# A change to a kernel

A Trainium2 kernel in raw Bass. Each change is traced through the code before it is run; then its result is given, and at the end why.

## The inputs

From the reference program:

~~~python
D_MODEL = 1024
BATCH = 1
SEQ = 512
DEPTH = 2
CHUNK = 64
HEAD_DIM = 64
ATT_HEADS = 6
ATT_WIDTH = ATT_HEADS * HEAD_DIM
ATT_LEFT_CHUNKS = 8
ATT_BAND = (ATT_LEFT_CHUNKS + 1) * CHUNK
REL_CLIP = 128
CONV_WIDTH = D_MODEL // 4
CONV_KERNEL = 31
RET_HEADS = 6
RET_WIDTH = RET_HEADS * HEAD_DIM
D_MIX = ATT_WIDTH + CONV_WIDTH + RET_WIDTH
D_IN = 3 * ATT_WIDTH + 2 * CONV_WIDTH + 4 * RET_WIDTH
SPLITS = (ATT_WIDTH, 2 * ATT_WIDTH, 3 * ATT_WIDTH,
          3 * ATT_WIDTH + 2 * CONV_WIDTH,
          3 * ATT_WIDTH + 2 * CONV_WIDTH + RET_WIDTH,
          3 * ATT_WIDTH + 2 * CONV_WIDTH + 2 * RET_WIDTH,
          3 * ATT_WIDTH + 2 * CONV_WIDTH + 3 * RET_WIDTH)
D_FF = 4 * D_MODEL
ROPE_BASE = 10000.0
EPS = 1e-6
NEG_INF = -1e30
MLA_HEADS = 6
MLA_NOPE = 64
MLA_ROPE = 32
MLA_V = 64
MLA_Q_LORA = 256
MLA_KV_LORA = 128
NSA_HEADS = 6
NSA_KV_HEADS = 2
NSA_GROUP = NSA_HEADS // NSA_KV_HEADS
NSA_BRANCHES = 3
CMP_LEN = 32
CMP_STRIDE = 16
CMP_HIDDEN = 128
def setup_inputs(seed=0):
    out = dict(first_inputs(seed))
    for name, value in second_inputs(seed + 1).items():
        if name != "x":
            out[name + "_2"] = value
    return out
def setup_inputs(seed=0):
    import zlib
    import numpy as np
    out = dict(_drawn_inputs(seed))
    spreads = {}
    factors = {'norm_mlp_pre': 2.995,
     'norm_mlp_post': 3.146,
     'conv_ln_g': 3.345,
     'conv_ln_b': 3.552,
     'ffn1_norm_2': 8.0,
     'mix_norm_2': 8.0,
     'mla_q_norm_2': 8.0,
     'mla_kv_norm_2': 8.0,
     'nsa_gate_bias_2': 8.0,
     'nsa_cmp_pos_k_2': 8.0,
     'nsa_cmp_w1_k_2': 3.269,
     'nsa_cmp_w2_k_2': 3.128,
     'nsa_cmp_pos_v_2': 14.96,
     'ffn2_norm_2': 8.0,
     'final_norm_2': 8.167}
    for name, (base, spread) in spreads.items():
        noise = np.random.default_rng([zlib.crc32(name.encode()), seed]).standard_normal(out[name].shape)
        drawn = base * np.exp(spread * noise) if base else spread * noise
        out[name] = __import__('jax').numpy.asarray(drawn.astype(out[name].dtype))
    for name, factor in factors.items():
        out[name] = (out[name] * factor).astype(out[name].dtype)
    return out
~~~

## The kernel

This version passes the check below. Parts that the changes do not touch are left out, as marked.

~~~python
from contextlib import ExitStack
import numpy as np
import concourse.bass as bass
from concourse import mybir
F32 = mybir.dt.float32
F32R = mybir.dt.float32r
BF16 = mybir.dt.bfloat16
ALU = mybir.AluOpType
ACT = mybir.ActivationFunctionType
AXX = mybir.AxisListType.X
P = 128
D = 1024
S = 512
KT = D // P
QT = S // P
LAYERS = 2
# ... lines 17 to 23 left out
HD = 64
EXP_LAG, TURN_LAG, PV_LAG = 1, 2, 3
# ... lines 26 to 28 left out
D_IN, FF1, HEADS1 = 3200, 4096, 6
T1 = FF1 // P
TAPS, CONV = 31, 256
BIAS_ROW = 640
D_IN2, FF2 = 2354, 2816
T2 = FF2 // P
# ... lines 35 to 42 stand in the diff
A_D = ((A_Q, A_K), (A_Q + 512, A_K + 512))
A_H = (MIX + 6 * 512, A_RQ + 512)
F_AT = 3072
YW = 544
G_WORDS = MIX + 8 * 512
# ... lines 48 to 59 left out
OUT_AT = 4096
MASK_AT = 6144
MASKS = 5
# ... lines 63 to 69 stand in the diff
A_FIRST = (0, 0)
A1_POST, A1_MLP, A1_MPOST, A1_NEXT = (8, 8, 0), (16, 9), (24, 17, 5), (32, 18)
A2_MIX, A2_Q, A2_KV, A2_MLP, A2_NEXT = (8, 8), (16, 16), (18, 18), (19, 19, 0), (27, 20)
# ... lines 73 to 79 left out
def constants():
    f = np.float32
    p = np.arange(P)
    c = np.zeros((P, C_WORDS), f)
    c[:, C_IDENT:C_IDENT + P] = np.eye(P)
    c[:, C_ONES:C_ONES + P] = 1.0
    c[:, C_BLK:C_BLK + P] = (p[:, None] // HD == p[None, :] // HD) / HD
# ... lines 87 to 96 stand in the diff
    masks[:, 0:P] = np.eye(P)
    masks[:, P:2 * P] = np.where(k > q, NEG, 0)
    masks[:, 2 * P:3 * P] = np.where(k // 64 > q // 64, NEG, 0)
    blk = np.arange(32)[None, None, :]
    tok = (p[:, None] + P * np.arange(QT)[None, :])[:, :, None]
    masks[:, 4 * P:] = np.where(q >= k, NEG, 0)
    masks[:, 3 * P:4 * P] = np.where(16 * blk + 31 > tok, NEG, 0).reshape(P, P)
    pos = np.arange(S, dtype=f)
    t1 = np.zeros((P, 4096), f)
    log_g = np.log1p(-(2.0 ** (-5.0 - np.arange(HEADS1))))
    diff = (np.arange(S)[None, :] - p[:, None]).astype(np.float64)
    for h in range(HEADS1):
        t1[:, h * S:(h + 1) * S] = np.where(diff >= 0, np.exp(np.maximum(diff, 0) * log_g[h]) * HEAD_SCALE, 0)
# ... lines 110 to 116 stand in the diff
        a = (theta[np.where(first >= 0, first, 0) % half][:, None] * pos[None, :]).astype(f)
        on = (first >= 0)[:, None]
        t2[:, at:at + S] = np.where(on, np.cos(a), 1)
        t2[:, at + S:at + 2 * S] = np.where(on, np.where(first < half, -1, 1)[:, None] * np.sin(a), 0)
    partial(0, np.where(in_head < 16, in_head, -1), 8, P)
    partial(1024, np.where((p >= 64) & (p < 96), p - 64, -1), 16, P)
    t2[96:P, 1024:1536] = t2[64:96, 1536:2048]
    return c, masks, t1, t2
class Count:
    def __init__(self, sem, per, base=0, step=1):
        self.sem, self.per, self.base, self.step, self.k = sem, per, base, step, 0
    def at(self, layer, k):
        return layer * (self.per * self.step) + (self.base + k) * self.step
    def next(self):
        self.k += 1
        return self.sem
    def now(self, layer):
        return self.at(layer, self.k)
# ... lines 135 to 137 left out
class Counts:
    def evac(self, gr):
        return self.evacs[gr["bank"]]
    def emptied(self, layer, gr):
        return self.evac(gr).at(layer, gr["turn"] + 1)
# ... lines 143 to 147 left out
        entries.append(dict(kind="cmp", turn=t, t=t, new=True, done=False))
# ... lines 149 to 166 left out
    for nth, gr in enumerate(groups):
# ... lines 168 to 177 left out
def weave(*lists):
    keyed = [((i + 0.5) / len(steps), n, i, step) for n, steps in enumerate(lists) for i, step in enumerate(steps)]
    return [k[3] for k in sorted(keyed, key=lambda k: k[:3])]
def plan_block1():
    units, groups = [], {}
    def add(name, kind, col, **more):
        units.append(("w_in", col))
        groups[name] = dict(name=name, kind=kind, unit=len(units) - 1, **more)
        return ("g", name)
    def add_turned(name, col, t, at, **more):
        groups[name] = dict(name=name, kind="turn", of=name + "f", tile=MIX + S * at, off=128 * t, pitch=384, frees="act", **more)
        return add(name + "f", "fm", col, frees="act", dst=MIX + S * at)
    def query(t):
        return add(f"q{t}", "fm", 128 * t, frees="act", dst=A_Q + S * t, scale=HEAD_SCALE)
    def qkv(t):
        return ([] if t == 1 else [query(t)]) + [
# ... lines 194 to 204 stand in the diff
        for h in (2 * t, 2 * t + 1):
            j = QT * h + jt
            groups[f"rs{j}"] = dict(name=f"rs{j}", kind="rs", j=j, frees="dve")
        return [("g", f"rs{QT * h + jt}") for h in (2 * t, 2 * t + 1)]
    def heads(t):
        steps = []
        for jt in range(QT):
            steps += score(t, jt)
            if jt:
                steps.append(("r_pv", QT * t + jt - 1))
        return steps + [("r_pv", QT * t + QT - 1), ("r_out", t)]
# ... lines 216 to 220 left out
    n_att = HEADS1 // 2 * QT
    def attend(a, z):
        return [(what, k) for k in range(a, z) for what in ("att", "weigh") if what == "att" or k <= n_att]
    def taps(a, z):
        return [("taps", k, k + 1) for k in range(a, z)]
    def in_order(steps, *names):
        return steps + [("g", n) for n in names]
    steps = qkv(0)
    steps.append(query(1))
    steps += [add(f"cg{t}", "fm", 1408 + 128 * t, frees="act", dst=A_SG + S * t, func="Sigmoid", keep=t == 0) for t in range(2)]
    steps.append(("g", "v0"))
# ... lines 232 to 241 stand in the diff
    order = [groups[s[1]] for s in steps if s[0] == "g"]
    n_in = len(units)
    units += [("w_out", 128 * m) for m in range(KT)] + [("w_up", t) for t in range(T1)] + [("w_down", t) for t in range(T1)]
    return units, order, groups, steps, n_in
def plan_block2():
# ... lines 247 to 251 left out
    groups, steps = {}, []
    def add(name, kind, src, **more):
        if src is not None:
            units.append(src)
            more["unit"] = len(units) - 1
        groups[name] = dict(name=name, kind=kind, **more)
        return ("g", name)
    def add_turned(name, col, at, **more):
        groups[name] = dict(name=name, kind="turn", of=name + "f", tile=at, **more)
        return add(name + "f", "fm", ("w_in", col), frees="act", dst=at)
# ... lines 262 to 274 left out
    for name, at in tiles.items():
        groups[f"sn{name}"] = dict(name=f"sn{name}", kind="swap", of=f"n{name}", tile=at, rows=(0, P), perm="n", tab=0, frees="dve")
# ... lines 277 to 360 left out
def build(nc, x_in, cst, msk, tab1, tab2, scratch, out, w):
    with ExitStack() as ctx:
        def sb(name, shape, dt=F32):
            return ctx.enter_context(nc.sbuf_tensor(name, shape, dt))
        x = sb("x", [P, KT, S])
        hh, hl = sb("hh", [P, KT, S], F32R), sb("hl", [P, KT, S], F32R)
        raw = sb("raw", [P, RING, UNIT])
        whi, wlo = sb("whi", [P, RING, UNIT], F32R), sb("wlo", [P, RING, UNIT], F32R)
        fshi, fslo = sb("fshi", [P, 3, S], F32R), sb("fslo", [P, 3, S], F32R)
        G = sb("G", [P, G_WORDS])
        tab = sb("tab", [P, 4096])
        c_sb = sb("c_sb", [P, C_WORDS])
        m_sb = sb("m_sb", [P, MASKS * P], BF16)
        prm = sb("prm", [P, PRM_WORDS])
# ... lines 375 to 380 stand in the diff
                return tab[rows[0]:rows[1], at - TAB_AT:at - TAB_AT + n]
            return G[rows[0]:rows[1], at:at + n]
        def cs(at, rows=(0, P), n=P):
            return c_sb[rows[0]:rows[1], at:at + n]
        def half(k):
            return (HD * k, HD * k + HD)
        ident, ones, blk, tri, minus = cs(C_IDENT), cs(C_ONES), cs(C_BLK), cs(C_TRI), cs(C_NONES)
        identb, causal, chunked, cmpmask, sticky = (m_sb[:, P * i:P * i + P] for i in range(MASKS))
        sq, rstd, tmp = [g(SCR_SQ), g(SCR_SQ + S)], g(SCR_RSTD), [g(SCR_TMP), g(SCR_TMP + S)]
# ... lines 390 to 401 left out
        for units, order, groups, steps, wo in ((units1, order1, groups1, steps1, wo1), (units2, order2, groups2, steps2, wo2)):
# ... lines 403 to 425 left out
        b1, b2 = blocks
# ... lines 427 to 440 left out
        n1, n_entries = len(att_e), len(entries)
        n_act = sum(e["act"] for e in entries)
        made = {}
        def counts_of(b):
            c = Counts()
            def signal(name, per1, per2, start=0, step=1):
                if name not in made:
                    made[name] = sem(name)
                if b == 0:
                    return Count(made[name], per1, start, step)
                return Count(made[name], per2, start + LAYERS * per1, step)
            c.hi_done = signal("hi_done", b1["n"], b2["n"])
            c.lo_done = signal("lo_done", b1["n"], b2["n"], RING)
            c.group_done = signal("group_done", b1["groups_n"], b2["groups_n"])
# ... lines 455 to 460 stand in the diff
            c.rn_rstd = signal("rn_rstd", 4, 5)
            c.rn_tmp = signal("rn_tmp", 8, 11)
            c.rn_hi = signal("rn_hi", 24, 35)
# ... lines 464 to 533 left out
        rows_zero, gain_in, masks_ready, ident_in, decay_in, rows_in = sem("rows_zero"), sem("gain_in"), sem("masks_ready"), sem("ident_in"), sem("decay_in"), sem("rows_in")
# ... lines 535 to 544 left out
        def pair_tile(at, n, rows=(0, P)):
            return g(at, 2 * S, rows).rearrange("p (e n) -> p e n", e=2)[:, :, 0:n]
        def stick_tile(at, jt):
            n = S - P * jt
# ... lines 549 to 554 stand in the diff
            return g(B_P[e["q"] % P_BUFS] + S * head, n)
        def pt_tile(e):
            return pair_tile(C_PT, S, (0, 32)) if e["kind"] == "cmp" else pair_tile(B_PT[e["q"] % 2], e["n"])
        def turned_banks(e):
# ... lines 559 to 575 left out
        def _(sp):
            sp.dma_start(c_sb[:, C_IDENT:C_BLK], cst[:, C_IDENT:C_BLK]).then_inc(ident_in, 16)
            sp.dma_start(G[0:LAYERS * HEADS1, ROWS_AT:ROWS_AT + 257], w["attn_rel_bias"].rearrange("l h n -> (l h) n")).then_inc(rows_in, 16)
# ... lines 579 to 582 left out
            def load(c, b, l, n, at=None, k=0):
# ... lines 584 to 591 left out
                if kind == "w_early":
                    src = w["w_out_2"][la, :, arg:arg + P].rearrange("a (k p) n -> p (a k) n", p=HD)
                    early8 = slot3(raw, s, 640).rearrange("p (k n) -> p k n", k=5)
                    for j in range(2):
                        sp.dma_start(early8[HD * j:HD * j + HD, 0:3, :], src[:, 6 + 3 * j:9 + 3 * j, :]).then_inc(done, 16)
# ... lines 597 to 609 left out
                elif kind == "w_in2":
                    for j in range(2):
                        c0 = 416 + 64 * arg + 192 * j
                        src = w["w_in_2"][la, :, c0:c0 + HD].rearrange("a (k p) n -> p (a k) n", p=P)
                        sp.dma_start(cols8[:, :, HD * j:HD * j + HD], src).then_inc(done, 16)
# ... lines 615 to 624 left out
                elif kind == "w_ukv":
                    src = w["mla_w_ukv_2"][la, :, :].rearrange("a p (h n) -> p (a h) n", h=MLA_H)
                    for e_ in range(2):
                        sp.dma_start(raw[:, s, 384 * e_:384 * e_ + 384].rearrange("p (h n) -> p h n", h=MLA_H), src[:, :, HD * e_:HD * e_ + HD]).then_inc(done, 16)
# ... lines 629 to 650 left out
            for l in range(LAYERS):
                for n in range(b1["wo"] + b1["n_out"]):
                    load(c1, b1, l, n)
                    if l == 0 and n == 3:
                        sp.dma_start(c_sb[:, C_BLK:C_WORDS], cst[:, C_BLK:C_WORDS]).then_inc(const_in, 16)
# ... lines 656 to 672 left out
        def _(pool):
# ... lines 674 to 678 left out
            rows = LAYERS * HEADS1
            pool.wait_ge(bias_sem, 3)
            pool.dma_start(scratch, G[0:rows, EXT_AT:EXT_AT + BIAS_ROW]).then_inc(scr_dma, 16)
            pool.wait_ge(scr_dma, 16)
            c = c1
            for l in range(LAYERS):
# ... lines 685 to 691 left out
                for t in range(2):
                    src = w["conv_w"][bass.ds(l, 1), :, P * t:P * t + P].rearrange("a k p -> p (a k)")
                    pool.dma_start(prm[:, P1_CW + TAPS * t:P1_CW + TAPS * t + TAPS], src, allow_slow_non_contiguous=True).then_inc(done, 16)
                pool.wait_ge(c.x_ready.sem, c.x_ready.at(l, 0))
                def tables(p):
                    src = bass.AP(tensor=scratch.tensor, offset=(l * HEADS1 + 2 * p) * BIAS_ROW, ap=[[1, P], [BIAS_ROW, 2], [1, S]])
                    pool.dma_start(g(A_H[p % 2], 2 * S).rearrange("p (e n) -> p e n", e=2), src).then_inc(c.h_in[p % 2].sem, 16)
# ... lines 699 to 705 stand in the diff
                        p_ = att_p(j, head, att_e[j]["n"])
                        pool.tensor_scalar(p_, p_, st[:, 4 + head:5 + head], None, ALU.mult).then_inc(c.scaled.sem, 1)
# ... lines 708 to 713 stand in the diff
                else:
                    first_gain(c2, 0, "ffn1_norm_2")
                    pool.dma_start(fin_g[:, :], w["final_norm_2"].rearrange("(k p) -> p k", p=P), allow_slow_non_contiguous=True).then_inc(gain_in, 16)
            c = c2
            pool.wait_ge(c.rn_lo.sem, c.rn_lo.at(0, 0))
            pool.dma_start(tab[:, 0:2048], tab2).then_inc(tab_in, 16)
            for l in range(LAYERS):
# ... lines 721 to 727 left out
                for name, at in (("nsa_cmp_pos_k_2", P2_PK), ("nsa_cmp_pos_v_2", P2_PV)):
                    src = w[name][la, :, :].rearrange("a t d -> d (a t)")
                    for j in range(2):
                        pool.dma_start(prm[HD * j:HD * j + HD, at:at + 32], src, allow_slow_non_contiguous=True).then_inc(done, 16)
                for name, at in (("nsa_cmp_w2_k_2", P2_WK), ("nsa_cmp_w2_v_2", P2_WV)):
                    pool.dma_start(prm[:, at:at + HD], w[name][la, :, :].rearrange("a p n -> (a p) n")).then_inc(done, 16)
                for e in soft_entry:
# ... lines 735 to 738 left out
                    for head in range(2):
# ... lines 740 to 744 left out
                        pool.tensor_scalar(p_, p_, st[:, 4 + head:5 + head], gate, ALU.mult, ALU.mult).then_inc(c.pair_scaled.sem, 1)
# ... lines 746 to 751 left out
        def _(act):
# ... lines 753 to 811 left out
            def attend(c, l, j):
                e = j - EXP_LAG
                if 0 <= e < n1:
                    st, n = stat[:, e % 4, :], att_e[e]["n"]
                    act.wait_ge(c.maxed.sem, c.maxed.at(l, e + 1))
                    for head in HEADS:
                        p_ = att_p(e, head, n)
                        act.activation(p_, p_, ACT.Exp, bias=st[:, head:head + 1], accum_out=st[:, 2 + head:3 + head]).then_inc(c.exped.sem, 1)
                k = j - TURN_LAG
                if 0 <= k < n1 and k % 2:
                    act.wait_ge(c.turned.sem, c.turned.at(l, k + 1))
                    if k >= 2:
                        act.wait_ge(c.pv.sem, c.pv.at(l, k - 1))
                    act.activation(att_pt(k), bank[:, 4:6, 0:att_e[k]["n"]], ACT.Copy).then_inc(c.pt[1].sem, 1)
                k = j - PV_LAG
                if 0 <= k < n1 and att_e[k]["i"] == QT - 1:
                    act.wait_ge(c.pv.sem, c.pv.at(l, k + 1))
                    act.activation(g(MIX + S * att_e[k]["p"]), bank[:, 6, :], ACT.Copy).then_inc(c.o_done.sem, 1)
# ... lines 830 to 845 left out
            def group(c, b, l, gr):
# ... lines 847 to 850 left out
                if kind == "cvar" or kind == "rvar":
                    tiles = [A_SG, A_SG + S] if kind == "cvar" else [A_RQ + S * gr["t"]]
                    to = [A_Y, A_Y + S] if kind == "cvar" else [A_RK + S * gr["t"]]
                    act.wait_ge(c.evac(b["groups"]["cm" if kind == "cvar" else f"lm{gr['t']}"]).sem, c.emptied(l, b["groups"]["cm" if kind == "cvar" else f"lm{gr['t']}"]))
# ... lines 855 to 858 left out
                    act.activation(g(to[0]), bk[:, :], ACT.Ln, scale=1.0 / CONV if kind == "cvar" else 1.0, bias=eps[:, 0:1]).then_inc(evac, 1)
                    act.wait_ge(c.evac(gr).sem, c.emptied(l, gr))
                    act.activation(g(to[0]), g(to[0]), ACT.Exp, scale=-0.5).then_inc(c.ln_rstd.sem, 1)
                    return
                if gr["frees"] != "act" or not gr.get("evac", True):
                    if gr["name"] == "gates":
                        act.wait_ge(c.evac(gr).sem, c.emptied(l, gr))
                        act.activation(g(M_GATE, 72), g(M_GATE, 72), ACT.Sigmoid).then_inc(c.gate.sem, 1)
                        act.preload_act_table_set(LN_SET)
                    return
                act.wait_ge(c.group_done.sem, c.group_done.at(l, gr["done"]))
                if kind == "ukv_k":
# ... lines 871 to 876 stand in the diff
                    act.activation(g(gr["dst"], S, r), bk[r[0]:r[1], :], act_func(gr.get("func")), scale=gr.get("scale", 1.0)).then_inc(evac, 1)
                    if gr.get("func") and not gr.get("keep"):
                        act.preload_act_table_set(LN_SET)
# ... lines 880 to 958 left out
            for l in range(LAYERS):
# ... lines 960 to 963 left out
                if l == 0:
                    act.dma_start(tab[:, :], tab1).then_inc(decay_in, 16)
                act.wait_ge(c.prm_in.sem, c.prm_in.at(l, 7))
                for s in b["steps"][4:]:
# ... lines 968 to 971 left out
                    elif s[0] == "r_out":
                        act.wait_ge(c.r_pv.sem, c.r_pv.at(l, QT * s[1] + QT))
                        act.activation(g(A_RQ + S * s[1]), bank[:, 7, :], ACT.Copy).then_inc(c.r_o.sem, 1)
                    elif s[0] == "conv_out":
                        for t in range(2):
                            act.wait_ge(c.cv_out.sem, c.cv_out.at(l, t + 1))
                            act.activation(g(MIX + S * (3 + t)), g(A_SG + S * t), ACT.Silu, scale=prm[:, P1_LG + t:P1_LG + t + 1],
                                           bias=prm[:, P1_LB + t:P1_LB + t + 1]).then_inc(c.act_step.next(), 1)
# ... lines 980 to 982 left out
                    elif s[0] == "gated":
                        act.preload_act_table_set(SILU_SET)
                        for t in range(3):
                            act.wait_ge(c.evac(b["groups"][f"rg{t}"]).sem, c.emptied(l, b["groups"][f"rg{t}"]))
                        act.activation(g(MIX + S * 5, 3 * S), g(MIX + S * 5, 3 * S), ACT.Silu).then_inc(c.gated.sem, 1)
                    elif s[0] == "r_square":
                        act.wait_ge(c.evac(b["groups"]["lm2"]).sem, c.emptied(l, b["groups"]["lm2"]))
                        act.activation(g(A_RK + S * s[1]), g(A_RQ + S * s[1]), ACT.Square).then_inc(c.ln_sq.sem, 1)
                    elif s[0] == "ln_set":
                        act.preload_act_table_set(LN_SET)
                    elif s[0] == "mix":
# ... lines 994 to 996 left out
                        elif k < 5:
                            act.wait_ge(c.act_step.sem, c.act_step.now(l))
                        else:
                            act.wait_ge(c.ret_out.sem, c.ret_out.at(l, k - 4))
                        act.activation(mix_tiles[0][k], g(MIX + S * k), ACT.Copy).then_inc(c.mix_hi.sem, 1)
# ... lines 1002 to 1061 left out
                            act.wait_ge(c.group_done.sem, c.group_done.at(l, b["groups"][f"c0{k - 2}"]["done"]))
# ... lines 1063 to 1065 left out
                            act.wait_ge(c.evac(b["groups"][f"cq{t}"]).sem, c.emptied(l, b["groups"][f"cq{t}"]))
                            square(c, l, A2_Q, t, g(M_CQ + S * t), narrow)
                    elif s[0] == "sq":
                        act.wait_ge(c.evac(b["groups"]["ckv"]).sem, c.emptied(l, b["groups"]["ckv"]))
# ... lines 1070 to 1107 left out
                            act.wait_ge(c.group_done.sem, c.group_done.at(l, b["groups"]["ckv"]["done"]))
# ... lines 1109 to 1147 left out
        def _(dve):
# ... lines 1149 to 1175 left out
            def add_squares(c, l, at, t):
# ... lines 1177 to 1179 left out
                dve.tensor_tensor(sq[0], sq[0], sq_slot(t), ALU.add).then_inc(c.rn_acc.sem, 1)
            def add_post(c, l, at, t):
                if t < 5:
# ... lines 1183 to 1185 left out
                    dve.tensor_tensor(sq[0], sq[0], post_sq[t], ALU.add).then_inc(c.rn_acc.sem, 1)
# ... lines 1187 to 1189 left out
            def gained_low(c, l, b0, t, gains, nth=None):
                dve.wait_ge(c.rn_hi.sem, c.rn_hi.at(l, b0 + (t if nth is None else nth) + 1))
                dve.scalar_tensor_tensor(out=hl[:, t, :], in0=x[:, t, :], scalar=gains[:, t:t + 1], in1=hh[:, t, :].bitcast(F32),
                                         op0=ALU.mult, op1=ALU.subtract).then_inc(c.rn_lo.sem, 1)
            def mixing_norm(c, b, l, r, r0, gains, n0):
                def scaled(gr):
                    bk = bank[:, gr["bank"], :]
                    dve.wait_ge(c.group_done.sem, c.group_done.at(l, gr["done"]))
                    dve.scalar_tensor_tensor(out=g(gr["dst"]), in0=bk, scalar=gr.get("scale", 1.0), in1=rstd, op0=ALU.mult,
                                             op1=ALU.mult).then_inc(c.evac(gr).sem, 1)
# ... lines 1200 to 1207 left out
            def post_norm(c, l, r, x0, gains, bank0, behind=None):
                def add(t, ahead):
                    dve.wait_ge(c.dve_step.sem, c.dve_step.at(l, c.dve_step.k - ahead))
                    dve.tensor_tensor(x[:, t, :], x[:, t, :], tmp[t % 2], ALU.add).then_inc(c.x_ready.sem, 1)
                dve.wait_ge(c.rn_rstd.sem, c.rn_rstd.at(l, r))
                for t in range(KT):
# ... lines 1214 to 1216 left out
                    dve.scalar_tensor_tensor(out=tmp[t % 2], in0=y, scalar=gains[:, t:t + 1], in1=rstd, op0=ALU.mult, op1=ALU.mult).then_inc(c.dve_step.next(), 1)
# ... lines 1218 to 1225 left out
            def attend(c, l, j):
                k = j - TURN_LAG
                if 0 <= k < n1 and k % 2 == 0:
                    dve.wait_ge(c.turned.sem, c.turned.at(l, k + 1))
                    if k >= 2:
                        dve.wait_ge(c.pv.sem, c.pv.at(l, k - 1))
                    dve.tensor_copy(att_pt(k), bank[:, 4:6, 0:att_e[k]["n"]]).then_inc(c.pt[0].sem, 1)
            def weigh(c, l, j):
# ... lines 1234 to 1237 left out
                if j < n1:
# ... lines 1239 to 1244 left out
                    if j >= 4:
                        dve.wait_ge(c.scaled.sem, c.scaled.at(l, 2 * j - 6))
# ... lines 1247 to 1269 left out
            def cmp_max(c, l):
# ... lines 1271 to 1273 left out
                dve.tensor_reduce(top.rearrange("p (e m) -> p e m", e=2), s_, AXX, ALU.max, negate=True).then_inc(c.dve_step.next(), 1)
                dve.wait_ge(c.dve_step.sem, c.dve_step.now(l))
                for e in range(2):
                    dst = g(C_P + 384 * e, 384).rearrange("p (m n) -> p m n", n=32)
                    ins = dve.tensor_tensor(dst, s_[:, e, :, :], g(C_ST + 12 * e, 12).unsqueeze(2).to_broadcast([P, 12, 32]), ALU.add)
                    if e == 0:
                        ins.then_inc(c.dve_step.next(), 1)
                ins.then_inc(c.cmp_sub.sem, 1)
            def cmp_sum(c, l):
# ... lines 1283 to 1287 left out
                dve.tensor_reduce(total, p_, AXX, ALU.add).then_inc(c.dve_step.next(), 1)
                dve.wait_ge(c.dve_step.sem, c.dve_step.now(l))
                dve.reciprocal(total, total).then_inc(c.dve_step.next(), 1)
                dve.wait_ge(c.dve_step.sem, c.dve_step.now(l))
                dve.tensor_tensor(by_head, by_head, cs(C_VALID, n=QT).unsqueeze(1).to_broadcast([P, NSA_H, QT]), ALU.mult).then_inc(c.dve_step.next(), 1)
                dve.wait_ge(c.dve_step.sem, c.dve_step.now(l))
                dve.wait_ge(c.gate.sem, c.gate.at(l, 1))
                dve.tensor_tensor(by_head, by_head, gates, ALU.mult).then_inc(c.dve_step.next(), 1)
                dve.wait_ge(c.dve_step.sem, c.dve_step.now(l))
                dve.tensor_tensor(p_, p_, total.unsqueeze(2).to_broadcast([P, 24, 32]), ALU.mult).then_inc(c.cmp_p.sem, 1)
            def taps(c, l, a, z):
                for k in range(a, z):
                    for t in range(2):
                        y_, acc, wk = g(A_Y + YW * t + k), g(A_SG + S * t), prm[:, P1_CW + TAPS * t + k:P1_CW + TAPS * t + k + 1]
                        if k == 0:
                            if t == 0:
                                dve.wait_ge(c.dve_step.sem, c.dve_step.now(l))
                                for u in range(2):
                                    dve.wait_ge(c.evac(b1["groups"][f"ca{u}"]).sem, c.emptied(l, b1["groups"][f"ca{u}"]))
                            dve.tensor_scalar(acc, y_, wk, prm[:, P1_CB + t:P1_CB + t + 1], ALU.mult, ALU.add).then_inc(c.dve_step.next(), 1)
                            continue
                        dve.wait_ge(c.dve_step.sem, c.dve_step.at(l, tap_at[t]))
                        ins = dve.scalar_tensor_tensor(out=acc, in0=y_, scalar=wk, in1=acc, op0=ALU.mult, op1=ALU.add)
                        if k == TAPS - 1 and t == 1:
                            ins.then_inc(c.taps.sem, 1)
                        else:
                            ins.then_inc(c.dve_step.next(), 1)
                            tap_at[t] = c.dve_step.k
# ... lines 1316 to 1324 stand in the diff
                dve.tensor_tensor(swapped, swapped, tab[r[0]:r[1], (t0 + S):(t0 + 2 * S)], ALU.mult).then_inc(c.dve_step.next(), 1)
                dve.tensor_tensor(tile, tile, tab[r[0]:r[1], t0:t0 + S], ALU.mult).then_inc(c.dve_step.next(), 1)
                dve.wait_ge(c.dve_step.sem, c.dve_step.now(l))
                dve.tensor_tensor(tile, swapped, tile, ALU.add).then_inc(evac, 1)
            def key_pe(c, b, l):
                made, now, beside = b["groups"]["gatesf"], (64, 96), (96, P)
                dve.wait_ge(c.evac(made).sem, c.emptied(l, made))
                dve.tensor_tensor(g(M_PE, S, now), g(M_POSX, S, beside), tab[96:P, 1024:1024 + S], ALU.mult).then_inc(c.dve_step.next(), 1)
                dve.tensor_tensor(g(M_POSX, S, now), g(M_POSX, S, now), tab[64:96, 1024:1024 + S], ALU.mult).then_inc(c.dve_step.next(), 1)
                dve.wait_ge(c.dve_step.sem, c.dve_step.now(l))
                dve.tensor_tensor(g(M_PE, S, beside), g(M_POSX, S, now), g(M_PE, S, now), ALU.add).then_inc(c.key_pe.sem, 1)
                dve.wait_ge(c.key_pe.sem, c.key_pe.at(l, 1))
                dve.tensor_tensor(g(M_PE, S, now), g(M_POSX, S, now), g(M_PE, S, now), ALU.add).then_inc(c.key_pe.sem, 1)
            def turn_q(c, b, l, h):
                made = b["groups"][f"mq{h}"]
                dve.wait_ge(c.evac(made).sem, c.emptied(l, made))
                both = g(M_Q + S * h, S, (HD, P))
                dve.tensor_tensor(both, both, tab[HD:P, 1024:1024 + S], ALU.mult).then_inc(c.turn_q.sem, 1)
            def blocks(c, b, l, k):
                kv, u = k // 2, k % 2
                if k == 0:
                    dve.wait_ge(c.prm_in.sem, c.prm_in.at(l, 11))
                    dve.memset(g(M_POSX), 0.0).then_inc(c.dve_step.next(), 1)
                    dve.wait_ge(c.dve_step.sem, c.dve_step.now(l))
                dve.wait_ge(c.evac(b["groups"]["nvc" if kv else "snkc"]).sem, c.emptied(l, b["groups"]["nvc" if kv else "snkc"]))
# ... lines 1350 to 1352 left out
                for odd in range(2):
                    for j in range(2):
# ... lines 1355 to 1358 left out
                        if (odd, j) == (1, 1):
                            dve.wait_ge(c.dve_step.sem, c.dve_step.now(l))
                            dve.tensor_tensor(dst, tok, pe_, ALU.add).then_inc(c.px.sem, 1)
                        else:
                            dve.tensor_tensor(dst, tok, pe_, ALU.add).then_inc(c.dve_step.next(), 1)
                dve.wait_ge(c.px_hi.sem, c.px_hi.at(l, k + 1))
                dve.tensor_tensor(fslo[:, k % 2, :], g(M_POSX), fshi[:, k % 2, :].bitcast(F32), ALU.subtract).then_inc(c.px_lo.sem, 1)
            def group(c, b, l, gr):
# ... lines 1367 to 1370 left out
                if kind == "ukv_k":
                    if gr["name"] == "mk0":
                        dve.wait_ge(c.key_pe.sem, c.key_pe.at(l, 2))
                    for head in range(2):
                        dve.tensor_copy(g(gr["dst"] + S * head, S, (HD, P)), g(M_PE, S, (HD, P))).then_inc(c.kpe.sem, 1)
                if kind == "cvar":
                    dve.wait_ge(c.ln_rstd.sem, c.ln_rstd.at(l, gr["nth"]))
                    for t in range(2):
                        dve.tensor_tensor(g(A_SG + S * t), g(A_SG + S * t), g(A_Y), ALU.mult).then_inc(c.cv_out.sem, 1)
                if kind == "rvar":
                    t = gr["t"]
                    dve.wait_ge(c.ln_rstd.sem, c.ln_rstd.at(l, gr["nth"]))
                    dve.tensor_tensor(g(A_RQ + S * t), g(A_RQ + S * t), g(A_RK + S * t), ALU.mult).then_inc(c.dve_step.next(), 1)
# ... lines 1384 to 1389 left out
                elif kind == "ukv_k":
                    dve.tensor_copy(g(gr["dst"], S, (0, HD)), bk[0:HD, :]).then_inc(c.dve_step.next(), 1)
                    dve.tensor_copy(g(gr["dst"] + S, S, (0, HD)), bk[HD:P, :]).then_inc(evac, 1)
                elif gr["name"] == "gates":
                    for t in range(QT):
                        ins = dve.tensor_tensor(g(M_GATE + 18 * t, 18), bk[:, P * t:P * t + 18], prm[:, P2_GB:P2_GB + 18], ALU.add)
                        if t < QT - 1:
                            ins.then_inc(c.dve_step.next(), 1)
                    ins.then_inc(evac, 1)
                elif kind == "rs":
# ... lines 1400 to 1406 left out
                    dve.tensor_tensor(g(A_D[u % 2][h % 2], n), bk[:, 0:n], tab[:, S * h:S * h + n], ALU.mult).then_inc(evac, 1)
                elif kind == "cmean":
                    for t in range(2):
                        ins = dve.scalar_tensor_tensor(out=g(A_SG + S * t), in0=bk[:, :], scalar=-1.0 / CONV, in1=g(A_SG + S * t), op0=ALU.mult, op1=ALU.add)
                        if t == 0:
                            ins.then_inc(c.dve_step.next(), 1)
# ... lines 1413 to 1416 left out
                elif "glu" in gr:
                    t = gr["glu"]
                    dve.wait_ge(c.evac(b["groups"][f"cg{t}"]).sem, c.emptied(l, b["groups"][f"cg{t}"]))
                    dve.memset(g(A_Y + YW * t, TAPS - 1), 0.0).then_inc(c.dve_step.next(), 1)
                    dve.tensor_tensor(g(A_Y + YW * t + TAPS - 1), bk[:, :], g(A_SG + S * t), ALU.mult).then_inc(evac, 1)
# ... lines 1422 to 1426 left out
                    dve.tensor_copy(g(gr["dst"], 384), bk[:, 0:384]).then_inc(evac, 1)
                else:
                    r = gr.get("rows", (0, P))
                    dve.tensor_copy(g(gr["dst"], S, r), bk[r[0]:r[1], :]).then_inc(evac, 1)
            ret_at = {}
            def rmul(c, l, t):
                dve.wait_ge(c.gated.sem, c.gated.at(l, 1))
                dve.wait_ge(c.dve_step.sem, c.dve_step.at(l, ret_at[t]))
                dve.tensor_tensor(g(MIX + S * (5 + t)), g(MIX + S * (5 + t)), g(A_RQ + S * t), ALU.mult).then_inc(c.ret_out.sem, 1)
# ... lines 1436 to 1463 left out
            rows, ext = LAYERS * HEADS1, EXT_AT
            dve.memset(G[0:rows, ext:ext + BIAS_ROW], 0.0).then_inc(rows_zero, 1)
            dve.wait_ge(rows_zero, 1)
            dve.wait_ge(rows_in, 16)
            dve.tensor_copy(G[0:rows, ext:ext + 256], G[0:rows, ROWS_AT + 1:ROWS_AT + 257]).then_inc(bias_sem, 1)
# ... lines 1469 to 1494 left out
            for l in range(LAYERS):
# ... lines 1496 to 1502 left out
                for s in b["steps"][4:]:
                    if s[0] == "g":
                        group(c, b, l, b["groups"][s[1]])
                    elif s[0] == "att":
# ... lines 1507 to 1512 stand in the diff
                        k = s[1]
                        dve.wait_ge(c.mix_hi.sem, c.mix_hi.at(l, k + 1))
                        dve.tensor_tensor(mix_tiles[1][k], g(MIX + S * k), mix_tiles[0][k].bitcast(F32), ALU.subtract).then_inc(c.mix_lo.sem, 1)
# ... lines 1516 to 1532 left out
                def squared(i, first=False, last=False):
                    for j in range(4):
# ... lines 1535 to 1542 left out
                        dve.tensor_tensor(tmp[j % 2], bank[:, OUT_BANK + 1 + j, :], rstd, ALU.mult).then_inc(c.up_norm.sem, 1)
                        dve.wait_ge(c.up_norm.sem, c.up_norm.at(l, j + 1 + i * 4))
                        dve.scalar_tensor_tensor(out=f_tile(i * 4 + j), in0=tmp[j % 2], scalar=0.0, in1=tmp[j % 2], op0=ALU.max,
                                                 op1=ALU.mult).then_inc(c.f_done.sem, 1)
# ... lines 1547 to 1560 left out
            def mlp(l, n0, f0, d0, r):
                def gated(i, first=False, last=False):
                    for j in range(4):
# ... lines 1564 to 1570 left out
                        if j % 2 == 0:
# ... lines 1572 to 1574 left out
                            dve.tensor_tensor(tmp[t], bank[:, 4 + j, :], rstd, ALU.mult).then_inc(c.g_norm.sem, 1)
                        else:
                            f = f_tile(i * 2 + t)
                            dve.tensor_tensor(f, bank[:, 4 + j, :], rstd, ALU.mult).then_inc(c.u_norm.sem, 1)
                            dve.wait_ge(c.u_norm.sem, c.u_norm.at(l, f0 + t + 1 + i * 2))
                            dve.wait_ge(c.silu.sem, c.silu.at(l, f0 + t + 1 + i * 2))
                            dve.tensor_tensor(f, f, rt[t], ALU.mult).then_inc(c.f2_done.sem, 1)
# ... lines 1582 to 1586 left out
            def half_update(l, n0, d0, t):
# ... lines 1588 to 1591 left out
                dve.scalar_tensor_tensor(out=x[:, t, :], in0=bank[:, y_bank(t), :], scalar=0.5, in1=x[:, t, :], op0=ALU.mult, op1=ALU.add).then_inc(c.x_ready.sem, 1)
# ... lines 1593 to 1682 left out
        def _(pe):
# ... lines 1684 to 1705 left out
            def need(c, b, l, *names):
                for bk in (0, 1, *JOINT_BANKS):
                    late = [b["groups"][n] for n in names if b["groups"][n]["bank"] == bk]
                    if late:
                        last = max(late, key=lambda gr: gr["turn"])
                        pe.wait_ge(c.evac(last).sem, c.emptied(l, last))
            def attend(c, b, l, j):
                if j < n1:
                    p, i, n = att_e[j]["p"], att_e[j]["i"], att_e[j]["n"]
                    q = P * i
                    if i == 0:
                        need(c, b, l, f"q{p}", f"k{p}", f"v{p}")
                    if j:
                        pe.wait_ge(c.biased.sem, c.biased.at(l, j))
                    for head in HEADS:
                        r = half(head)
                        pe.matmul(bank[:, 2 + head, 0:n], g(A_Q + S * p + q, P, r), g(A_K + S * p, n, r), start=True, stop=False)
                    for head in HEADS:
                        ins = pe.matmul(bank[:, 2 + head, q:q + P], identb, chunked, start=False, stop=True)
                    ins.then_inc(c.qk.sem, 1)
                k = j - TURN_LAG
                if 0 <= k < n1:
                    if k:
                        pe.wait_ge(c.pt[(k - 1) % 2].sem, c.pt[(k - 1) % 2].at(l, (k - 1) // 2 + 1))
                    pe.wait_ge(c.scaled.sem, c.scaled.at(l, 2 * k + 2))
                    for head in HEADS:
                        for kt in range(att_e[k]["i"] + 1):
                            ins = pe.transpose(bank[:, 4 + head, P * kt:P * kt + P], att_p(k, head, att_e[k]["n"])[:, P * kt:P * kt + P], ident)
                    ins.then_inc(c.turned.sem, 1)
                k = j - PV_LAG
                if 0 <= k < n1:
                    p, i = att_e[k]["p"], att_e[k]["i"]
                    pe.wait_ge(c.pt[k % 2].sem, c.pt[k % 2].at(l, k // 2 + 1))
                    if i == 0 and p:
                        pe.wait_ge(c.o_done.sem, c.o_done.at(l, p))
                    for kt in range(i + 1):
                        for head in HEADS:
                            r = half(head)
                            ins = pe.matmul(bank[r[0]:r[1], 6, P * i:P * i + P], g(A_V + 384 * kt + HD * (2 * p + head), HD),
                                            att_pt(k)[:, head, P * kt:P * kt + P], start=kt == 0, stop=kt == i)
                    ins.then_inc(c.pv.sem, 1)
# ... lines 1747 to 1828 left out
            def group(c, b, l, gr):
# ... lines 1830 to 1846 left out
                elif kind == "turn":
                    need(c, b, l, gr["of"])
                    for t in range(QT):
                        ins = pe.transpose(bk[:, P * t:P * t + P], g(gr["tile"] + P * t, P), ident)
# ... lines 1851 to 1857 stand in the diff
                        if gr["name"] == "mq0":
                            pe.wait_ge(c.rn_lo.sem, c.rn_lo.at(l, 25 + k))
                        ins = mm3(bk[:, :], cols(whi, s, k, P * gr["j"], P, 384), cols(wlo, s, k, P * gr["j"], P, 384),
# ... lines 1861 to 1874 left out
                elif kind == "w2":
                    need(c, b, l, f"c{gr['kv']}1")
                    for j in range(2):
                        hid = g(M_HID + 64 * gr["kv"] + 32 * j, 32)
                        if gr["kv"] == 0:
                            ins = pe.matmul(bk[HD * j:HD * j + HD, 0:32], prm[:, P2_WK:P2_WK + HD], hid, start=True, stop=True)
                        else:
                            ins = pe.matmul(bk[0:32, HD * j:HD * j + HD], hid, prm[:, P2_WV:P2_WV + HD], start=True, stop=True)
                elif kind == "rs":
# ... lines 1884 to 1890 stand in the diff
                    for t in range(2):
                        ins = pe.matmul(bk[:, :], ones, g(A_SG + S * t), start=t == 0, stop=t == 1)
                elif kind == "cvar":
# ... lines 1894 to 1951 left out
            def first_two(c, b, l, units, banks, rn, tiles=range(KT), total=None, freed=None):
                for nth, k in enumerate(tiles):
                    pe.wait_ge(c.rn_lo.sem, c.rn_lo.at(l, rn + nth + 1))
# ... lines 1955 to 1992 left out
            def joint(c, b, l, n0, r0, sums=None, freed=None):
                for k in range(KT):
                    pe.wait_ge(c.rn_lo.sem, c.rn_lo.at(l, r0 + k + 1))
# ... lines 1996 to 2016 left out
            def mixing(c_, b_, l_, n0, r0, c, l, a, x0, behind):
# ... lines 2018 to 2020 left out
                joint(c_, b_, l_, n0, r0, sums, lambda bk: pe.wait_ge(c.x_ready.sem, c.x_ready.at(l, x0 + bk - DOWN_BANK + 1)))
# ... lines 2022 to 2094 left out
                            pe.wait_ge(c.evac(b["groups"]["ckv"]).sem, c.emptied(l, b["groups"]["ckv"]))
# ... lines 2096 to 2186 left out
        consts.append(nc.dram_tensor(name, a.shape, mybir.dt.from_np(a.dtype), kind="ExternalInput").ap())
# ... lines 2188 to 2192 left out
~~~

## The check

Each version is built for the chip and then run in the instruction-level simulator with its race detector on. The run must end, and the outputs must be finite and agree with the reference within bounds. A version can fail by a data race, a semaphore race, a deadlock, NaN or inf, wrong values, a read of memory that it has not written, or a refusal by the build. The simulator fills memory that was never written with NaN and refuses most reads of bytes that still belong to an earlier tile.

## Change 1, to the kernel above

~~~diff
--- before.py
+++ after.py
@@ -35,8 +35,8 @@
 MLA_H, MLA_D, SB_H, NSA_H = 6, 96, 4, 6
 CMP_N = 31
 MLA_SCALE, HEAD_SCALE = float(96) ** -0.5, 0.125
-C_IDENT, C_ONES, C_BLK, C_TRI, C_NONES, C_PERM_R, C_PERM_N, C_VALID = [128 * i for i in range(8)]
-C_WORDS = 7 * 128 + 4
+C_IDENT, C_ONES, C_BLK, C_TRI, C_NONES, C_PERM_N, C_VALID = [128 * i for i in range(7)]
+C_WORDS = 6 * 128 + 4
 SCR_SQ, SCR_RSTD, SCR_TMP, SCR_SQ2 = 0, 1024, 1536, 2560
 A_P, A_PT = (0, 1024), (2048, 3072)
 A_Q, A_K, A_V, A_SG, A_Y, A_RQ, A_RK, A_RV, MIX = 4096, 5632, 7168, 8704, 9728, 10816, 12352, 13888, 15424
@@ -63,7 +63,7 @@
 X_AT = 8192
 ROWS_AT, EXT_AT = 12352, 12800
 SB_AT = [0, 512, 896, 1152]
-ACT_STEPS, DVE_STEPS = (2, 18), (95, 37)
+ACT_STEPS, DVE_STEPS = (2, 18), (89, 37)
 NSA_PAIRS, T_LAG, O_LAG, P_BUFS = 3, 4, 5, 4
 MIX_ORDER = (6, 7, 3, 4, 5, 0, 1, 2)
 EARLY, LATE = MIX_ORDER[:5], MIX_ORDER[5:]
@@ -87,10 +87,8 @@
     c[:, C_TRI:C_TRI + P] = np.where(p[:, None] >= p[None, :], -1, 0)
     c[:, C_NONES:C_NONES + P] = -1.0
     in_head = p % HD
-    partner_r = p - in_head + (in_head + 32) % HD
     partner_n = np.where(in_head < 8, p + 8, np.where(in_head < 16, p - 8, p))
-    for at, partner in ((C_PERM_R, partner_r), (C_PERM_N, partner_n)):
-        c[partner, at + p] = 1.0
+    c[partner_n, C_PERM_N + p] = 1.0
     c[:, C_VALID:C_VALID + QT] = (p[:, None] + P * np.arange(QT)[None, :]) >= 31
     q, k = p[:, None], p[None, :]
     masks = np.zeros((P, MASKS * P), f)
@@ -110,7 +108,7 @@
     inv = (f(1.0) / (f(10000.0) ** np.linspace(0, 1, 32, dtype=f))).astype(f)
     ang = (inv[in_head % 32][:, None] * pos[None, :]).astype(f)
     t1[:, 3072:3584] = np.cos(ang)
-    t1[:, 3584:4096] = np.where(in_head < 32, -1, 1)[:, None] * np.sin(ang)
+    t1[:, 3584:4096] = np.where(in_head < 32, 1, -1)[:, None] * np.sin(ang)
     t2 = np.zeros((P, 2048), f)
     def partial(at, first, half, rows):
         theta = (f(500000.0) ** (-np.arange(half, dtype=f) / f(half))).astype(f)
@@ -194,11 +192,9 @@
                 add(f"k{t}", "fm", 384 + 128 * t, frees="dve", dst=A_K + S * t),
                 add_turned(f"v{t}", 768 + 128 * t, t, 3, dst=A_V)]
     def ret_qkv(t):
-        for m, at in (("q", A_RQ), ("k", A_RK)):
-            groups[f"s{m}{t}"] = dict(name=f"s{m}{t}", kind="swap", of=f"r{m}{t}", tile=at + S * t, rows=(0, P), perm="r", tab=3072, frees="dve")
-        return [add(f"rq{t}", "fm", 1664 + 128 * t, frees="act", dst=A_RQ + S * t),
-                add(f"rk{t}", "fm", 2048 + 128 * t, frees="act", dst=A_RK + S * t), ("g", f"sq{t}"),
-                add_turned(f"rv{t}", 2432 + 128 * t, t, 4, dst=A_RV), ("g", f"sk{t}")]
+        return [add(f"rq{t}", "fm", 1664 + 128 * t, frees="act", dst=A_RQ + S * t), ("spin", f"rq{t}", 2 * t, A_RQ + S * t),
+                add(f"rk{t}", "fm", 2048 + 128 * t, frees="act", dst=A_RK + S * t), ("spin", f"rk{t}", 2 * t + 1, A_RK + S * t),
+                add_turned(f"rv{t}", 2432 + 128 * t, t, 4, dst=A_RV), ("spun", 2 * t, A_RQ + S * t), ("g", f"rv{t}"), ("spun", 2 * t + 1, A_RK + S * t)]
     def gate(t):
         return add(f"rg{t}", "fm", 2816 + 128 * t, frees="act", dst=MIX + S * (5 + t))
     def score(t, jt):
@@ -232,10 +228,10 @@
     steps += [add(f"ca{t}", "fm", 1152 + 128 * t, frees="dve", glu=t) for t in range(2)]
     steps += weave(in_order(qkv(1), "v1"), attend(0, 3), taps(0, 5))
     r0 = ret_qkv(0)
-    steps += weave(in_order(r0, "rv0"), attend(3, 6), taps(5, 11))
+    steps += weave(r0, attend(3, 6), taps(5, 11))
     steps += weave(in_order(qkv(2), "v2"), attend(6, 8), taps(11, 16))
-    steps += weave(in_order(ret_qkv(1), "rv1"), heads(0), attend(8, 11), taps(16, 23))
-    steps += weave(in_order(ret_qkv(2), "rv2"), heads(1), attend(11, n_att + PV_LAG), taps(23, TAPS))
+    steps += weave(ret_qkv(1), heads(0), attend(8, 11), taps(16, 23))
+    steps += weave(ret_qkv(2), heads(1), attend(11, n_att + PV_LAG), taps(23, TAPS))
     steps += weave([("mix", 0), gate(0), ("mix", 1), ("g", "lm0"), ("g", "cm"), gate(1), ("mix", 2), ("g", "lv0"), ("g", "cv"), ("g", "lm1"), gate(2), ("g", "lv1")], heads(2))
     steps += [("ahead",), ("early", 0), ("g", "lm2"), ("gated",), ("r_square", 2), ("rmul", 0), ("rmul", 1), ("early", 1), ("early", 2)]
     steps += [("conv_out",), ("mix", 3), ("mix", 4), ("ln_set",), ("g", "lv2"), ("mix", 5), ("mix", 6), ("rmul", 2), ("mix", 7)]
@@ -375,6 +371,7 @@
         fin_g = sb("fin_g", [P, KT])
         stat = sb("stat", [P, 4, 6])
         eps = sb("eps", [P, 1])
+        half_turn = sb("half_turn", [P, S])
         bank = ctx.enter_context(nc.psum_tensor("bank", [P, 8, S], F32))
         def g(at, n=S, rows=(0, P)):
             if at >= TAB_AT:
@@ -455,6 +452,8 @@
             c.evacs = {p: signal(f"evac{p}", b1["evacs"][p], b2["evacs"][p]) for p in (0, 1, *JOINT_BANKS)}
             c.x_ready = signal("x_ready", 16, 24, KT)
             c.rn_sq = signal("rn_sq", 32, 27)
+            c.r_spin = signal("r_spin", 8 * (HEADS1 // 2), 0)
+            c.r_spun = signal("r_spun", HEADS1, 0)
             c.rn_acc = signal("rn_acc", 10, 7)
             c.rn_used = signal("rn_used", 18, 20)
             c.rn_ln = signal("rn_ln", 4, 5)
@@ -549,6 +548,8 @@
             return g(at + 2 * SB_AT[jt], 2 * n).rearrange("p (e n) -> p e n", e=2)
         def stick_step(s):
             return s // QT, QT - 1 - s % QT, 2 + 2 * (s % 2)
+        def spin_tile(nth):
+            return half_turn[:, :] if nth % 2 else g(MIX + 5 * S)
         def score_banks(e):
             return 2 - 2 * (e["q"] % 2)
         def p_tile(e, head, n):
@@ -699,7 +700,7 @@
                 tables(0)
                 pool.dma_start(prm[:, P1_MPOST:P1_MPOST + KT], columns("norm_mlp_post", l, KT), allow_slow_non_contiguous=True).then_inc(c.mpost_in.sem, 16)
                 tables(1)
-                for j in range(n1):
+                def weighed(j):
                     st = stat[:, j % 4, :]
                     pool.wait_ge(c.rcp.sem, c.rcp.at(l, j + 1))
                     for head in HEADS:
@@ -708,6 +709,28 @@
                     if j == QT - 1:
                         pool.wait_ge(c.biased.sem, c.biased.at(l, QT))
                         tables(2)
+                def spin(done_pairs, name, nth, at):
+                    made = b1["groups"][name]
+                    if nth == 0:
+                        pool.wait_ge(decay_in, 16)
+                    if nth >= 2:
+                        pool.wait_ge(c.r_spun.sem, c.r_spun.at(l, nth - 1))
+                    pool.wait_ge(c.evac(made).sem, c.emptied(l, made))
+                    pool.wait_ge(c.scaled.sem, c.scaled.at(l, done_pairs))
+                    for r in range(0, P, 32):
+                        to = r ^ 32
+                        pool.wait_ge(c.r_spin.sem, c.r_spin.at(l, 4 * nth + r // 32))
+                        pool.tensor_tensor(spin_tile(nth)[to:to + 32, :], g(at, S, (r, r + 32)), tab[r:r + 32, 3584:4096], ALU.mult).then_inc(c.r_spin.sem, 1)
+                spun = weighed_pairs = 0
+                for s in b1["steps"]:
+                    if s[0] == "weigh" and s[1] >= EXP_LAG:
+                        if spun:
+                            pool.wait_ge(c.r_spin.sem, c.r_spin.at(l, 4 * spun))
+                        weighed(s[1] - EXP_LAG)
+                        weighed_pairs = s[1] - EXP_LAG + 1
+                    elif s[0] == "spin":
+                        spin(2 * weighed_pairs, *s[1:])
+                        spun += 1
                 pool.wait_ge(c.rn_lo.sem, c.rn_lo.at(l, 2 * KT))
                 if l + 1 < LAYERS:
                     first_gain(c1, l + 1, "norm_mix_pre")
@@ -871,6 +894,8 @@
                     act.activation(g(gr["dst"], S, (0, HD)), bk[0:HD, :], ACT.Copy).then_inc(c.act_step.next(), 1)
                     act.activation(g(gr["dst"] + S, S, (0, HD)), bk[HD:P, :], ACT.Copy).then_inc(evac, 1)
                 elif kind in ("fm", "uq"):
+                    if gr["name"] == "rg0":
+                        act.wait_ge(c.r_spun.sem, c.r_spun.at(l, HEADS1))
                     if gr["name"] == "rq1":
                         act.wait_ge(c.biased.sem, c.biased.at(l, 2 * QT))
                     r = gr.get("rows", (0, P))
@@ -1316,9 +1341,14 @@
                     if k == 0:
                         tap_at[0], tap_at[1] = c.dve_step.k - 1, c.dve_step.k
             tap_at = [0, 0]
+            def spun(c, l, nth, at):
+                if nth == 0:
+                    dve.wait_ge(decay_in, 16)
+                dve.wait_ge(c.r_spin.sem, c.r_spin.at(l, 4 * nth + 4))
+                dve.tensor_tensor(g(at), g(at), tab[:, 3072:3584], ALU.mult).then_inc(c.dve_step.next(), 1)
+                dve.wait_ge(c.dve_step.sem, c.dve_step.now(l))
+                dve.tensor_tensor(g(at), g(at), spin_tile(nth), ALU.add).then_inc(c.r_spun.sem, 1)
             def swap(c, l, gr, bk, evac):
-                if gr["name"] == "sq0":
-                    dve.wait_ge(decay_in, 16)
                 r = gr["rows"]
                 tile, t0 = g(gr["tile"], S, r), gr["tab"]
                 swapped = bk[r[0]:r[1], :]
@@ -1507,6 +1537,8 @@
                         attend(c, l, s[1])
                     elif s[0] == "weigh":
                         weigh(c, l, s[1])
+                    elif s[0] == "spun":
+                        spun(c, l, *s[1:])
                     elif s[0] == "taps":
                         taps(c, l, s[1], s[2])
                     elif s[0] == "mix":
@@ -1851,7 +1883,7 @@
                 elif kind == "swap":
                     r = gr["rows"]
                     need(c, b, l, gr["of"])
-                    at = {"r": C_PERM_R, "n": C_PERM_N}[gr["perm"]]
+                    at = C_PERM_N
                     ins = pe.matmul(bk[0:r[1], :], cs(at, r, r[1]), g(gr["tile"], S, r), start=True, stop=True)
                 elif kind == "uq":
                     for k in range(2):
@@ -1884,7 +1916,8 @@
                     h, jt = gr["j"] // 4, gr["j"] % 4
                     r, n = half(h % 2), S - P * jt
                     if jt == 0:
-                        need(c, b, l, f"sq{h // 2}", f"sk{h // 2}", f"rv{h // 2}")
+                        need(c, b, l, f"rv{h // 2}")
+                        pe.wait_ge(c.r_spun.sem, c.r_spun.at(l, h // 2 * 2 + 2))
                     ins = pe.matmul(bk[:, 0:n], g(A_RK + S * (h // 2) + P * jt, P, r), g(A_RQ + S * (h // 2) + P * jt, n, r), start=True, stop=True)
                 elif kind == "cmean":
                     pe.wait_ge(c.taps.sem, c.taps.at(l, 1))
~~~

### Trace

1. The diff, hunk by hunk.
   - Constants: C_PERM_R goes, and C_WORDS falls from 900 to 772.
   - DVE_STEPS for block 1 goes from 95 to 89.
   - `constants()`: one permutation is left. The sign of the sine table at `t1[:, 3584:4096]` flips.
   - `ret_qkv`: swap groups `sq`/`sk` become `spin`/`spun` steps. `rv` moves inside the list, and three weaves drop `in_order`.
   - New SBUF tensor `half_turn` [128, 512] F32.
   - New semaphores `r_spin` (24 per layer) and `r_spun` (6 per layer).
   - `spin_tile`: odd nth uses half_turn, even nth uses `MIX + 5 * S`.
   - Pool: the loop over `n1` becomes a walk over `b1["steps"]` with `weighed` and `spin`.
   - ACT: `rg0` waits on r_spun.
   - DVE: new `spun` and its dispatch. The `sq0` wait on decay_in leaves `swap`.
   - PE: the swap uses C_PERM_N only. `rs` waits on `rv` and r_spun.

2. Constants. C_VALID is now 768 and C_WORDS is 772, so the four valid columns fit. The load `C_BLK:C_WORDS` follows the names. `c[partner_n, C_PERM_N + p] = 1.0` sets the same ones as the old loop did for that table. The only printed reader of C_PERM_R was the swap, and it is gone.

3. Does the sign flip match the new data flow? Formerly the product was taken at the destination p, with sign -1 for in_head < 32. Now `tab[r:r + 32, 3584:4096]` is read at the source and the product is written to `to = r ^ 32`. A source at rows 32..63 (sign -1) goes to rows 0..31, which need -1. A source at rows 0..31 (+1) goes to rows 32..63, which need +1. The angle uses `in_head % 32`, so it is equal for partners. r = 64 and 96 swap in the same way inside the second head. The values agree with the old rotation.

4. Step counts. The old swap made two dve_step increments and one evac increment. Six swaps gave 12. `spun` makes one dve_step increment, so six give 6. 95 - 12 + 6 = 89, as written. r_spin is 8 * 3 = 24 = 6 tiles * 4 quarters, and r_spun is 6. Both have per2 = 0, so block 2 takes nothing.

5. Spin by hand, layer 0, on Pool.
   - nth = 0: waits decay_in 16, then evac of rq0, then scaled at 2 * weighed_pairs. Quarter r = 0 waits r_spin 0, r = 32 waits 1, r = 64 waits 2, r = 96 waits 3. The value after it is 4.
   - nth = 3: waits r_spun 2, then quarters at 12, 13, 14, 15.
   - nth = 5: waits r_spun 4, quarters 20 to 23, ending at 24.
   - Layer 1 starts at `at(1, 0)` = 24, which matches.

   Each quarter waits for the previous one, so the increments are serial, and the Trainium skill's GPSIMD warning about cores running ahead of each other is met between them. A `weighed` after a spin waits `4 * spun`, and a spin after a `weighed` waits `scaled`.

6. Is the operand form legal? Both inputs start at the same partition r, are 32 rows of FP32 SBUF, and the output starts at 0, 32, 64 or 96. PSUM is not touched. The shifted output partition is new for Pool in the printed code; `key_pe` on DVE already writes 64 from inputs at 96. The skill's GPSIMD page describes each core working on its native 16 partitions for `tensor_tensor`, and does not say that an output in another quadrant is refused. This stays a residual doubt.

7. Spun. `dve.wait_ge(c.r_spin.sem, c.r_spin.at(l, 4 * nth + 4))` orders the cosine multiply after all four Pool reads of the tile and after all writes of spin_tile. Pool waited for ACT's evac, so the write by ACT is ordered through it. The add waits `dve_step.now`, as the skill's VectorE page asks for a same-engine read after write. The result increments r_spun.

8. Reuse of spin tiles. nth = 2 waits r_spun 1, so spun 0 has read MIX + 5S. nth = 3 waits 2, so spun 1 has read half_turn. nth = 4 and 5 wait 3 and 4. half_turn is fully written by four quarters of 32 rows before `spun` reads it, so nothing unwritten is read.

9. Who else owns MIX + 5S = 17984..18496? A_H[0] starts at MIX + 6S. Attention outputs take MIX + 0..2S, turned v takes 3S and rv takes 4S, and convolution output takes 3S and 4S. Gate rg0 writes 5S. Its ACT evacuation now has `act.wait_ge(c.r_spun.sem, c.r_spun.at(l, HEADS1))`, which is 6, after spun 4 and spun 5. In layer 1, spin 0 waits on evac of that layer's rq0, which follows the previous MLP through PE. No overlap is unordered in the printed lines.

10. Score readers. For h = 0 and 1, PE waits r_spun 2. For h = 2 and 3 it waits 4, and for 4 and 5 it waits 6. Both tiles of the pair are finished by then. `rv` keeps its `need`. The rs evacuation on DVE reads `tab`. The decay_in wait moved from sq0 to spun 0, and spun 0 precedes heads(0) on DVE, so the table is still ordered.

11. Can Pool's step walk block itself? Weigh steps 1..12 call weighed(0)..weighed(11), which is n1 = 12 entries. weighed(k-1) needs the rcp that belongs to weigh step k under EXP_LAG; that DVE line is left out, but the range `k <= n_att` exists for exactly that tail.
    - spin 2 needs spun 0, which lies in an earlier weave.
    - rq1 on ACT waits biased 8, which is weigh(7), in `attend(6, 8)`, before ret_qkv(1).
    - weigh(j) on DVE waits `scaled` at 2j - 6, so weighed(j-4), at step weigh j-3, earlier.
    - PE's turn of k at att k + 2 needs weighed(k) at weigh k + 1, also earlier.

    Every wait points backward in the common step list, so no cycle appears.

12. tables(2) still runs at j = 3, in weigh(4), within `attend(3, 6)`. Its bias is first needed at entry 8. Spins 0 and 1 can delay it but depend on nothing after it.

13. Does `rv` inside the list keep its order? `add_turned` gives `rv{t}f`, then ("spun", 2t), then ("g", `rv{t}`), then ("spun", 2t + 1). A weave keeps each list's order. The turned tile at MIX + 4S is not touched by spin. The swap groups leave `order`, so banks and turns are planned anew; that planner is partly left out.

14. Space. half_turn adds 2048 bytes and c_sb gives back 512, so growth is 1536 bytes per partition. RING, UNIT and PRM_WORDS are left out, so the total cannot be formed. Two more semaphores likewise join an unseen count.

15. The remaining dispatchers on ACT and PE are partly left out, so how they treat unknown steps `spin` and `spun` is not shown.

16. Forecast. No printed line gives a race, a cycle or a wrong value. The riskiest new access is Pool's write to MIX + 5S, which rg0 later owns. It is closed by `c.r_spun.at(l, HEADS1)` on ACT and by `c.r_spun.at(l, nth - 1)` on Pool. What remains is the unseen space total and the shifted Pool output. The version is expected to pass.

Verdict before the run: it passes the check (chance of passing: 80 in 100).

### Result

The version passed the check. It also gave the right result on a Trainium2 chip.

## Why change 1 passed

A near version failed with a data race:

~~~text
RaceCondition: Serialization hazard (Pool instruction with Q7 core 2 writing SBUF partitions 32-47 then Pool instruction with Q7 core 0 writing SBUF partitions 32-47): the earlier instruction is Pool instruction #21 and engine Pool is only synchronized with Pool instructions through #19 when the current instruction issues; two Q7 cores both reading, or both writing, the same 16 SBUF partitions at the same time can corrupt data and hang the Pool engine (seen on trn2 hardware). Make the Pool engine wait for the earlier instruction's completion before it issues the current one.
Earlier instruction:
[cut]
~~~

From that version to this one:

~~~diff
--- before.py
+++ after.py
@@ -710,5 +710,5 @@
                         pool.wait_ge(c.biased.sem, c.biased.at(l, QT))
                         tables(2)
-                def spin(name, nth, at):
+                def spin(done_pairs, name, nth, at):
                     made = b1["groups"][name]
                     if nth == 0:
@@ -717,12 +717,19 @@
                         pool.wait_ge(c.r_spun.sem, c.r_spun.at(l, nth - 1))
                     pool.wait_ge(c.evac(made).sem, c.emptied(l, made))
+                    pool.wait_ge(c.scaled.sem, c.scaled.at(l, done_pairs))
                     for r in range(0, P, 32):
                         to = r ^ 32
+                        pool.wait_ge(c.r_spin.sem, c.r_spin.at(l, 4 * nth + r // 32))
                         pool.tensor_tensor(spin_tile(nth)[to:to + 32, :], g(at, S, (r, r + 32)), tab[r:r + 32, 3584:4096], ALU.mult).then_inc(c.r_spin.sem, 1)
+                spun = weighed_pairs = 0
                 for s in b1["steps"]:
                     if s[0] == "weigh" and s[1] >= EXP_LAG:
+                        if spun:
+                            pool.wait_ge(c.r_spin.sem, c.r_spin.at(l, 4 * spun))
                         weighed(s[1] - EXP_LAG)
+                        weighed_pairs = s[1] - EXP_LAG + 1
                     elif s[0] == "spin":
-                        spin(*s[1:])
+                        spin(2 * weighed_pairs, *s[1:])
+                        spun += 1
                 pool.wait_ge(c.rn_lo.sem, c.rn_lo.at(l, 2 * KT))
                 if l + 1 < LAYERS:
~~~

The riskiest place is Pool's quarter-by-quarter rotation. Each `pool.tensor_tensor(spin_tile(nth)[to:to + 32, :], g(at, S, (r, r + 32)), ...)` reads 32 rows and writes the other 32 of the head. Q7 cores count from an operand's start partition. A quarter of 32 rows uses cores 0 and 1 alone, and two quarters put the same core on any 16 partitions they share. A full-height `weighed` instruction puts cores 2 to 7 on partitions 32-127, where a quarter puts core 0 or 1, so a quarter and a `weighed` beside it put different cores on the same 16 partitions.

The near version had no wait on Pool's own completion between a `weighed` multiply and the quarter after it. Its message names core 2 writing partitions 32-47 and then core 0 writing partitions 32-47, with Pool synchronized only through #19 while the earlier instruction is #21. Core 2 on 32-47 fits a write that starts at partition 0, and core 0 a write that starts at 32. The likely pair is therefore a full-height `weighed` multiply followed by the first quarter (r = 0, to = 32); the cut message does not name the lines.

The passing version waits on completion at three places: `c.scaled.at(l, done_pairs)` before a spin, `c.r_spin.at(l, 4 * nth + r // 32)` before each quarter, and `c.r_spin.at(l, 4 * spun)` before the next `weighed`. The first removes the fault in the message and the third its mirror; by the core count, the wait between quarters is not what this rule needs. The deciding rule is in the message: two cores must not both read, or both write, the same 16 partitions at once, even where no data dependency exists.

The trace in hindsight. The forecast was right. Step 5 decided it: it runs the quarter waits by hand (0 to 3, then 12 to 15, ending at 24) and names the waits between `weighed` and spin both ways. The waits between `weighed` and spin are the ones that count; the quarters among themselves never put two cores on the same 16 partitions. The step rests on the skill's warning, which covers reading what another core wrote; the message's rule covers two reads or two writes on the same partitions.

Step 6 speaks of "each core working on its native 16 partitions"; the cores are counted from the operand's start partition. Step 16 then names as riskiest "Pool's write to MIX + 5S, which rg0 later owns"; the near version broke on Pool against Pool.

The pass settles the doubts on the shifted output, the space total and the semaphore count. Steps 11, 13, 14 and 15 rested partly on left-out lines.

To carry over. When work moves to Pool with operands that start at different partitions, count the Q7 cores from each operand's start and check for a completion wait between neighbouring Pool instructions whose different cores touch the same 16 partitions, even when they share no data.
